# A change to a kernel

A Trainium2 kernel in raw Bass. Each change is traced through the code before it is run; then its result is given, and at the end why.

## The inputs

From the reference program:

~~~python
D_MODEL = 1024
BATCH = 1
SEQ = 256
DEPTH = 2
GRID_W = 64
N_MEM = 256
EPS = 1e-6
POOL_WIDTH = D_MODEL // 2
POOL_GROUPS = 4
POOL_GROUP_W = POOL_WIDTH // POOL_GROUPS
POOL_WINDOWS = (2, 4, 8, 16)
MLA_HEADS = 8
MLA_NOPE = 64
MLA_ROPE = 32
MLA_V = 64
MLA_QK = MLA_NOPE + MLA_ROPE
Q_LORA = D_MODEL // 4
KV_LORA = D_MODEL // 8
ROPE_THETA = 10000.0
Q_BLOCK = 128
W_IN_EVEN = POOL_WIDTH + Q_LORA + KV_LORA + MLA_ROPE
MIX_EVEN = POOL_WIDTH + MLA_HEADS * MLA_V
NA_HEADS = 16
NA_HEAD_DIM = 64
NA_KH = 8
NA_KW = 16
NA_WIDTH = NA_HEADS * NA_HEAD_DIM
MEM_HEADS = 4
MEM_HEAD_DIM = D_MODEL // MEM_HEADS
D_FF = 4 * D_MODEL
N_A = DEPTH // 2
N_B = DEPTH - N_A
D_FF_2 = 2816
D_RNN = 1280
N_GATE_BLOCKS = 5
GATE_BW = D_RNN // N_GATE_BLOCKS
CONV_WIDTH = 4
LRU_C = 8.0
N_HEADS = 16
HEAD_DIM = D_MODEL // N_HEADS
DILATION_PAIRS = ((128, 1), (512, 4), (2048, 16))
N_GROUPS = len(DILATION_PAIRS)
DEEPNORM_ALPHA = float((2 * DEPTH) ** 0.25)
LN_EPS = 1e-5
NEG_INF = -1e30
def setup_inputs(seed=0):
    out = dict(first_inputs(seed))
    for name, value in second_inputs(seed + 1).items():
        if name != "x":
            out[name + "_2"] = value
    return out
def setup_inputs(seed=0):
    import zlib
    import numpy as np
    out = dict(_drawn_inputs(seed))
    spreads = {}
    factors = {'mix_norm_g': 3.968,
     'xattn_norm_g': 8.0,
     'mem_q_g': 8.0,
     'mem_tok_norm_g': 8.0,
     'mem_k_g': 8.0,
     'pool_scale': 4.604,
     'q_lora_g': 8.0,
     'kv_lora_g': 8.0,
     'mla_q_g': 8.0,
     'mla_k_g': 8.0,
     'na_q_g': 8.0,
     'na_k_g': 8.0,
     'na_rpb': 5.233,
     'rg_conv_b_2': 5.529,
     'rg_gate_b_2': 45.699}
    for name, (base, spread) in spreads.items():
        noise = np.random.default_rng([zlib.crc32(name.encode()), seed]).standard_normal(out[name].shape)
        drawn = base * np.exp(spread * noise) if base else spread * noise
        out[name] = __import__('jax').numpy.asarray(drawn.astype(out[name].dtype))
    for name, factor in factors.items():
        out[name] = (out[name] * factor).astype(out[name].dtype)
    return out
~~~

## The kernel

This version passes the check below. Parts that the changes do not touch are left out, as marked.

~~~python
from contextlib import ExitStack
import numpy as np
import concourse.bass as bass
from concourse import mybir
F32 = mybir.dt.float32
F32R = mybir.dt.float32r
ALU = mybir.AluOpType
ACT = mybir.ActivationFunctionType
AX = mybir.AxisListType
P = 128
S = 256
D = 1024
# ... lines 13 to 21 left out
EPS, LN_EPS = 1e-6, 1e-5
FC = 2816 // P
RC = 1280 // P
# ... lines 25 to 30 left out
DVE_RECENTRE = 3
# ... lines 32 to 126 left out
def build(nc, dram, out):
    ctx = ExitStack()
    with ctx:
# ... lines 130 to 148 left out
        pt = ctx.enter_context(nc.psum_tensor("pt", [P, 8, 512], F32))
# ... lines 150 to 198 left out
        eps, lneps = tiny[:, 0:1], tiny[:, 1:2]
# ... lines 200 to 203 left out
        ln_rest, ln_restsq, ln_var, ln_rs = (tiny[:, c:c + 2] for c in (50, 52, 54, 56))
        warm = tiny[:, 16:17]
        ln_shift = scr[:, 512:768]
        ln_rest_wide = scr[:, 0:S]
# ... lines 208 to 344 left out
        rest_wide = sem("rest_wide")
        rest_copied = sem("rest_copied")
        recentred = sem("recentred")
        var_ready = sem("var_ready")
        var_done = sem("var_done")
        ln_root = sem("ln_root")
        ln_inverse = sem("ln_inverse")
        rstd_wide = sem("rstd_wide")
        ln_scaled = sem("ln_scaled")
        ln_out = sem("ln_out")
        dve_step = sem("dve_step")
# ... lines 356 to 421 left out
        def _(pe):
# ... lines 423 to 859 left out
                pr = na_probs(h).rearrange("p (t k) -> p t k", t=2)
                for kt in range(2):
                    for t in range(2):
                        mm = nc.tensor.transpose(pt[:, NA_TURN_BANK[h % 2], kt * S + t * P:kt * S + t * P + P],
                                                 pr[:, t, kt * P:kt * P + P], ident)
                mm.then_inc(probs_turned, 1)
            def na_value(p):
                v = chunks(big, 16, 8)
                pe.wait_ge(turned_copied, h_na + 2 * p + 2)
                pe.wait_ge(act_ready, ACT0["na"] + p - 1)
                for kt in range(2):
                    for c in range(2):
                        at = kt * 1024 + (2 * p + c) * 64
                        mm = nc.tensor.matmul(pt[64 * c:64 * c + 64, NA_OUT_BANK[p % 2], 0:S], v[:, at:at + 64],
                                              na_probs_t(c)[:, kt * S:kt * S + S], start=(kt == 0), stop=(kt == 1))
                mm.then_inc(heads_out, 2)
            def out_o_abreast(k):
                if k == 0:
                    pe.wait_ge(biased, NA_HEADS - 2)
                abreast("out_o", from_act("na"), k, 2,
                        lambda b, hi, lo, kq, start, stop: halves(4 + b, hi, lo, act_both[:, kq], start, stop), False)
            project_tokens("na_v", within=in_values)
            pe.wait_ge(acc_free, ACC0["na_v"] + 4)
            pe.wait_ge(pads_zeroed, 1)
            na_scores(2)
            for p in range(PAIRS):
                na_turn(2 * p)
                na_turn(2 * p + 1)
                if p + 3 < PAIRS:
                    na_scores(p + 3)
                for k in {4: (0,), 5: (1, 2), 6: (3, 4), 7: (5,)}.get(p, ()):
                    out_o_abreast(k)
                na_value(p)
            out_o_abreast(6)
            project("out_o", 8, acts, from_act("na"), begun=7, bank0=4)
            memory_attention(1)
            mlp(1)
            def column_sums(bank, src, start):
                for t in range(2):
                    mm = nc.tensor.matmul(pt[:, bank + t, 0:1], src[:, t * P:t * P + P], ones[:, 0:1],
                                          start=start, stop=not start)
                return mm
            def broadcast_columns(bank, cols):
                for t in range(2):
                    mm = nc.tensor.matmul(pt[:, bank, t * P:t * P + P], cols[:, t:t + 1].broadcast_to([P, P]), ident,
                                          start=True, stop=True)
                return mm
            def into_layer_norm(name, kc, wait_src, n, first_k=0, wide=2, begun=0):
                def each(m):
                    if m.base == FIRST_MEAN - 1:
                        pe.wait_ge(first_sum, (FIRST_MEAN - 1) * (n + 1))
                        nc.tensor.matmul(pt[:, 4, 0:S], minus_mean if kc <= RC else ones, mean_sum, start=True, stop=True
                                         ).then_inc(mean_ready, 1)
                project(name, kc, acts, wait_src, each=each, first_k=first_k, follows=kc > 8,
                        shift=(minus_mean, mean_sum) if kc <= RC else None, wide=wide, begun=begun)
                pe.wait_ge(sq_sum, 6 * (n + 1))
                column_sums(4, spare[:, 0, :], True)
                pe.wait_ge(rest_part, 2 * (n + 1))
                column_sums(6, rest_sum, True)
                pe.wait_ge(acc_free, LN_ACC[n] + DC)
                column_sums(6, y[:, DC - 1, :], False).then_inc(rest_ready, 1)
                pe.wait_ge(lnsq_ready, DC * (n + 1))
# ... lines 922 to 930 stand in the diff
                into_layer_norm(f"fo{l}{f}", FC, from_act(f"fi{l}{f}"), n)
            swiglu(0, 0, "b2", 0)
            u0, m0 = UNIT0["rg"], ACC0["rg"]
            pe.wait_ge(acc_free, m0 - 1)
            first_high("rg", "ln0", False)
            for kq in range(1, DC):
                pe.wait_ge(in_ready, IN0["ln0"] + kq + 1)
                w = slice(kq * P, kq * P + P)
                for j in range(3):
                    mm = three(pt[:, j, 0:S], w_hi[:, (u0 + j) % RING, w], w_lo[:, (u0 + j) % RING, w],
                               in_hi[:, kq, :], in_lo[:, kq, :], False, kq == DC - 1)
                    if kq == DC - 1:
                        mm.then_inc(unit_used, 1)
            for n, (kind, i) in enumerate(RG_ORDER):
                if n < 3:
                    continue
                slot = (u0 + n) % RING
                pe.wait_ge(lo_split, u0 + n + 1)
                if kind == "gate":
                    pe.wait_ge(act_ready, ACT0["conv"] + 2 * i + 2)
                    if i:
                        pe.wait_ge(gate_tanh, 4 * i)
                    for q in range(4):
                        for k in range(2):
                            w = slice((2 * q + k) * P, (2 * q + k) * P + P)
                            mm = three(pt[:, 4 + q, 0:S], w_hi[:, slot, w], w_lo[:, slot, w],
                                       act_hi[:, 2 * i + k, :], act_lo[:, 2 * i + k, :], k == 0, k == 1)
                else:
                    if kind == "y" and 4 <= i < 8:
                        pe.wait_ge(gate_tanh, 2 * RC)
                    else:
                        pe.wait_ge(acc_free, m0 + (i - 3 if kind == "u" else i + 7 if i < 4 else i + 3))
                    b = i % 4 if kind == "u" else rg_bank(i)
                    for k in range(DC):
                        w = slice(k * P, k * P + P)
                        mm = three(pt[:, b, 0:S], w_hi[:, slot, w], w_lo[:, slot, w],
                                   in_hi[:, k, :], in_lo[:, k, :], k == 0, k == DC - 1)
                mm.then_inc(unit_used, 1)
            into_layer_norm("rg_out", RC, from_act("lru", lambda k: k // 2 + 1), 1, first_k=RC)
            swiglu(0, 1, "ln1", 2)
            project("kv_k", 8, ins, from_in("ln2"), follows=True, wide=3, high="ln2")
            project_tokens("kv_v")
            swiglu(1, 0, None, 3)
            project("dq", 8, ins, from_in("ln3"), follows=True, wide=3, whole=True, high="ln3")
            for _ in range(6):
                nc.tensor.matmul(pt[:, 7, 0:S], in_hi[:, 0, 0:P], in_hi[:, 1, :], start=True, stop=True)
            pe.wait_ge(acc_free, ACC0["dq"] + 24)
            def dil_parts(p, c):
                r = slice(64 * c, 64 * c + 64)
                return [(c, g, cols, big[r, 8 * g + p, qs], big[r, 24 + p, keys]) for g in range(3)
                        for cols, keys, qs in ((slice(0, P), slice(0, P), slice(0, P)), (slice(P, TRI), slice(0, S), slice(P, S)))]
            def scored(c, g, cols, q, k):
                mm = nc.tensor.matmul(pt[:, 3 * c + g, cols], q, k, start=True, stop=True)
                if g == 2 and cols.start:
                    mm.then_inc(scores_ready, 1)
            def dil_lead(p):
                if p:
                    pe.wait_ge(max_ready, h0 + 2 * p - 1)
                scored(*dil_parts(p, 0)[0])
            def dil_scores(p):
                first, second = dil_parts(p, 0), dil_parts(p, 1)
                if p:
# ... lines 993 to 1059 left out
        def _(act):
            links = [0]
            def link(ins):
                links[0] += 1
                ins.then_inc(act_step, 1)
                act.wait_ge(act_step, links[0])
            def split(u):
# ... lines 1067 to 1072 left out
                nc.scalar.activation(w_hi[:, u.slot(), w], raw[:, u.slot(), w], ACT.Copy).then_inc(hi_split, 1)
# ... lines 1074 to 1085 left out
            def prepare(name, src):
                for k in range(DC):
                    nc.scalar.activation(in_hi[:, k, :], src[:, k, :], ACT.Copy,
                                         scale=gain(name, k)).then_inc(in_hi_ready, 1)
            def mem_high(n):
                act.wait_ge(mem_landed[n], 16)
                for k in (2 * n, 2 * n + 1):
                    nc.scalar.activation(in_hi[:, k, :], spare[:, k, :], ACT.Copy,
                                         scale=gain("mt", k)).then_inc(in_hi_ready, 1)
            def half_units(part):
                w = slice(512 * part, 512 * part + 512)
                for u in range(2):
                    act.wait_ge(raw_landed[u] if part else half_landed[u], 16)
                    nc.scalar.activation(w_hi[:, u, w], raw[:, u, w], ACT.Copy
# ... lines 1100 to 1103 left out
            def next_input(name):
                def go(m):
                    k = m.base
                    act.wait_ge(acc_free, ACC0[PRODUCER[name]] + k + 1)
                    nc.scalar.activation(in_hi[:, k, :], x[:, k, :], ACT.Copy,
                                         scale=1.0 if name == "b2" else gain(name, k)).then_inc(in_hi_ready, 1)
                return go
            def rms_root(name):
                n = RMS.index(name)
                act.wait_ge(stat_ready, n + 1)
                nc.scalar.activation(root, pt[:, 4, 0:S], ACT.Sqrt, bias=eps, scale=1.0 / D).then_inc(root_ready, 1)
# ... lines 1115 to 1119 left out
            def mem_k_norms(m):
# ... lines 1121 to 1127 left out
                if 1 <= g <= MEM_HEADS:
# ... lines 1129 to 1131 left out
                    nc.scalar.activation(hroot[(g - 1) % 2][:, 0:S], pt[:, 6 + (g - 1) % 2, 0:S], ACT.Sqrt,
                                         bias=eps, scale=1.0 / 256).then_inc(hroot_ready, 1)
# ... lines 1134 to 1137 left out
            def vec_roots(name, width, rows=0):
                act.wait_ge(vec_sum, VEC0[name] + (16 if rows else 8))
                if rows:
                    nc.scalar.activation(all_rstd[0:rows], pt[0:rows, 6, 0:S], ACT.Sqrt, bias=eps[0:rows],
                                         scale=1.0 / width)
                h = MEM_HEADS if rows == 0 else rows
                nc.scalar.activation(q_rstd[:, :, 0:h],
                                     pt[:, 7, 0:2 * HEADS].rearrange("p (t h) -> p t h", t=2)[:, :, 0:h],
                                     ACT.Sqrt, bias=eps, scale=1.0 / width).then_inc(vec_root, 1)
            def attend(name, heads, exps, width, out_of):
                h0 = HEAD0[name]
                for s in range(1, heads + 4):
# ... lines 1150 to 1155 left out
                    if s >= 4:
# ... lines 1157 to 1159 left out
                        nc.scalar.activation(hi, o, ACT.Copy).then_inc(act_hi_ready, 1)
                    if 2 <= s < heads + 2:
# ... lines 1162 to 1165 left out
                        nc.scalar.activation(probs_t(h)[:, 0:width], pt[:, 6, 0:width], ACT.Copy
                                             ).then_inc(turned_copied, 1)
            def exps_plain(h):
                for t in range(2):
                    e = nc.scalar.activation(probs(h)[:, t * S:t * S + S], pt[:, h % 4, t * S:t * S + S], ACT.Exp,
                                             scale=q_rstd[:, t, h:h + 1], bias=nmax[h % 2][:, t:t + 1], accum_out=esum[h % 2][:, t:t + 1])
                return e
            def na_exps(h):
# ... lines 1174 to 1176 left out
                for t in range(2):
                    sums_t = na_sums[h % 4][:, t * NA_KEYS:t * NA_KEYS + NA_KEYS]
                    e = nc.scalar.activation(na_window(h, t), sums_t.rearrange("p (r c) -> p r c", r=GRID_H), ACT.Exp,
                                             bias=na_nmax[h % 4][:, t:t + 1], accum_out=na_esum[h % 4][:, t:t + 1])
                e.then_inc(exp_ready, 1)
            def na_copy(h):
                act.wait_ge(probs_turned, HEAD0["na"] + h + 1)
                act.wait_ge(heads_out, HEAD0["na"] + h // 2 * 2)
                nc.scalar.activation(na_probs_t(h), pt[:, NA_TURN_BANK[h % 2], :], ACT.Copy).then_inc(turned_copied, 1)
            def na_high(p):
                act.wait_ge(heads_out, HEAD0["na"] + 2 * p + 2)
                nc.scalar.activation(grid_rows(act_hi[:, p, :]), na_out(p), ACT.Copy).then_inc(act_hi_ready, 1)
# ... lines 1189 to 1202 left out
            def dil_exps(h):
                v = dil_sums[h % 3]
                act.wait_ge(max_ready, HEAD0["dil"] + h + 1)
                for t, r in ((0, slice(0, P)), (1, slice(P, TRI))):
                    e = nc.scalar.activation(v[:, :, r], v[:, :, r], ACT.Exp, scale=-1.0, bias=dil_nmax[h % 4][:, t:t + 1],
                                             accum_out=dil_esum[h % 8][:, t:t + 1])
                e.then_inc(exp_ready, 1)
            def dil_copy(h):
                act.wait_ge(probs_turned, HEAD0["dil"] + h + 1)
                act.wait_ge(heads_out, HEAD0["dil"] + h // 2)
                nc.scalar.activation(dil_probs_t(h), pt[:, 6, 0:TRI], ACT.Copy).then_inc(turned_copied, 1)
            def dil_attend():
                for s in range(PAIRS + 3):
                    if s >= 3:
                        act.wait_ge(heads_out, HEAD0["dil"] + s - 2)
                        nc.scalar.activation(big[:, 8 + s - 3, :], pt[:, 7, S:2 * S], ACT.Copy).then_inc(dil_wide, 1)
# ... lines 1219 to 1223 left out
                    if s >= 3:
                        act.wait_ge(dil_scaled, s - 2)
                        nc.scalar.activation(act_hi[:, s - 3, :], big[:, s - 3, :], ACT.Copy).then_inc(act_hi_ready, 1)
            act.wait_ge(loaded, 16)
            link(nc.scalar.activation(sp_s, gain("lam", 0, RC), ACT.Abs))
# ... lines 1229 to 1260 left out
            def latents(m):
                if m.base == 0:
                    act.wait_ge(hsum_ready, n + 1)
                    act.wait_ge(head_normed, n)
                    nc.scalar.activation(hroot[0][:, 0:S], pt[:, 6, 0:S], ACT.Sqrt, bias=eps, scale=1.0 / 256)
                    nc.scalar.activation(hroot[0][:, S:2 * S], pt[:, 6, S:2 * S], ACT.Sqrt, bias=eps,
                                         scale=1.0 / 128).then_inc(hroot_ready, 1)
                if m.base == 1:
                    act.wait_ge(head_normed, n + 1)
                    for k in range(3):
                        nc.scalar.activation(act_hi[:, 8 + k, :], big[:, 8 + k, :], ACT.Copy
                                             ).then_inc(act_hi_ready, 1)
            units("in_pool", after=latents)
            def queries(t):
# ... lines 1275 to 1278 left out
                for n in range(2):
                    nc.scalar.activation(q_tok[:, t, 4 * n:4 * n + 4, :],
                                         pt[:, 2 * t + n, 0:384].rearrange("p (h d) -> p h d", h=4), ACT.Copy
# ... lines 1282 to 1296 left out
            nc.scalar.activation(q_rstd, q_rstd, ACT.Sqrt, bias=eps_qk).then_inc(qk_root, 1)
            nc.scalar.activation(warm, eps_qk, ACT.Exp)
            act.wait_ge(mixed, 1)
            nc.scalar.activation(pooled[:, 0:512], pt[:, 6, :], ACT.Copy)
            nc.scalar.activation(pooled[:, 512:1024], pt[:, 7, :], ACT.Copy).then_inc(pool_read, 1)
            def mla_query_dims(p):
                act.wait_ge(queries_turned, p + 1)
                nc.scalar.activation(chunks(big, 4 + 2 * p, 2)[0:MLA_QK], pt[0:MLA_QK, p, :], ACT.Copy,
                                     scale=gain("mlaq", rows=MLA_QK)).then_inc(query_dims, 1)
            def mla_key_dims(p):
                act.wait_ge(keys_turned, p + 1)
                nc.scalar.activation(chunks(big, 12 + 2 * p, 2)[0:MLA_QK], pt[0:MLA_QK, 4 + p % 2, :], ACT.Copy
                                     ).then_inc(key_dims_act, 1)
            def mla_exps(h):
# ... lines 1311 to 1313 left out
                for t in range(2):
                    e = nc.scalar.activation(mla_probs(h)[:, t * S:t * S + S], pt[:, h % 4, t * S:t * S + S], ACT.Exp,
                                             scale=q_rstd[:, t, h:h + 1], bias=na_nmax[h % 4][:, t:t + 1],
                                             accum_out=na_esum[h % 4][:, t:t + 1])
                e.then_inc(exp_ready, 1)
            def mla_copy(h):
                act.wait_ge(probs_turned, HEAD0["mla"] + h + 1)
                act.wait_ge(heads_out, HEAD0["mla"] + h // 2 * 2)
                nc.scalar.activation(mla_probs_t(h), pt[:, 4 + h % 2, :], ACT.Copy).then_inc(turned_copied, 1)
            def mla_high(p):
                act.wait_ge(heads_out, HEAD0["mla"] + 2 * p + 2)
                nc.scalar.activation(act_hi[:, 4 + p, :], mla_out(p), ACT.Copy).then_inc(act_hi_ready, 1)
# ... lines 1326 to 1328 left out
            for g in range(4):
                nc.scalar.activation(act_hi[:, g, :], pt[:, 6 + g // 2, (g % 2) * S:(g % 2) * S + S],
                                     ACT.Copy, scale=gain("ps", g)).then_inc(act_hi_ready, 1)
# ... lines 1332 to 1361 left out
            def queries_after(name, norm, gained=False):
                def go(m):
                    root_at(norm)(m)
                    for c in range(3) if m.base == 3 else [m.base - 1] if m.base > 3 else []:
                        act.wait_ge(acc_free, ACC0[name] + c + 1)
                        vec_square("na" if name == "na_q" else name, c, 0)
                        if gained:
                            act.wait_ge(vec_sq, VEC0[name] + c + 1)
                            nc.scalar.activation(big[:, c, :], big[:, c, :], ACT.Copy, scale=gain(name, c % 2)
# ... lines 1371 to 1378 left out
            def mlp(l):
                for h in range(2):
                    name = f"ff1_{l}{h}"
                    r0 = HALF0[name]
                    def relu_half(m):
                        if not isinstance(m.i, int) or m.base + r0 >= 2:
                            act.wait_ge(relu_ready, m.shift(r0)(-1))
                        nc.scalar.activation(act_c[m.base % 2], pt[:, m.base % 4, S:2 * S], ACT.Copy
# ... lines 1387 to 1399 left out
            def first_units(name, before, after, middle):
                n, u0 = UNITS[name], UNIT0[name]
                for j in range(4):
                    split(Pos(u0 + j + RING))
                    if j == 0:
                        act.wait_ge(unit_used, u0 + 2)
                        before(Pos(0))
                        before(Pos(1))
                        middle()
                    if j == 2:
                        for m in range(2):
                            after(Pos(m))
                            act.wait_ge(unit_used, u0 + m + 3)
                            before(Pos(m + 2))
                after(Pos(2))
                after(Pos(3))
                for k, i in turns(act, n - 4, 4, last=1):
                    for j in range(4):
                        act.wait_ge(unit_used, Pos(u0 + 4 + k + j, i, 4)(1))
                        before(Pos(4 + k + j, i, 4))
                        split(Pos(u0 + 4 + k + j + RING, i, 4))
                        after(Pos(4 + k + j, i, 4))
            memory_attention(0)
            mlp(0)
            def keys_after(m):
                c = m.base + DC - 1
                act.wait_ge(acc_free, ACC0["na_q"] + c + 1)
                vec_square("na", c, 0)
            def values_after(m):
                if m.base == 0:
                    keys_after(Pos(DC))
                if m.base == 2:
                    vec_roots("na", 64, HEADS)
                if m.base == 4:
                    nc.scalar.activation(warm, eps, ACT.Exp)
                if m.base == 5:
                    na_exps(0)
                    na_exps(1)
            units("na_q", after=queries_after("na_q", "mix1"))
            units("na_k", after=keys_after)
            units("na_v", after=values_after, hold=True)
            act.wait_ge(unit_used, UNIT0["na_v"] + 8)
            act.wait_ge(acc_free, ACC0["na_v"] + 2)
            for t in range(2):
                nc.scalar.activation(chunks(big, 16, 8)[:, 1024 * t + 512:1024 * t + 1024], pt[:, 2 + t, :], ACT.Copy,
                                     scale=rcol[:, t:t + 1]).then_inc(acc_free, 1)
            na_attend()
            units("out_o", after=next_input("xa1"))
            memory_attention(1)
            mlp(1)
            def ln_squares(n):
                def square(k):
                    nc.scalar.activation(spare[:, k, :], y[:, k, :], ACT.Square).then_inc(lnsq_ready, 1)
                def after(m):
                    if m.base == 0:
                        nc.scalar.activation(warm, eps, ACT.Sqrt)
                    if m.base == FIRST_MEAN:
                        for k in range(FIRST_MEAN + 1):
                            act.wait_ge(centred, (FIRST_MEAN + 1) * n + k + 1)
                            square(k)
                    if m.base > FIRST_MEAN:
                        act.wait_ge(acc_free, LN_ACC[n] + m.base + 1)
# ... lines 1462 to 1469 stand in the diff
                    return nc.scalar.activation(out[:, k, :], y[:, k, :], ACT.Identity, bias=gain("lnb", n * DC + k))
                for k in range(DC):
                    act.wait_ge(ln_scaled, DC * n + k + 1)
                    if last:
                        shift(x, k).then_inc(ln_out, 1)
                    else:
                        shift(in_hi, k).then_inc(in_hi_ready, 1)
                    if k == 1:
                        split(Pos(held))
                if not last:
                    for k in range(DC):
                        shift(x, k).then_inc(ln_out, 1)
            def swiglu(l, f, n):
                q0 = [(0, 0), (0, 1), (1, 0), (1, 1)].index((l, f)) * FC
                m0 = ACC0[f"fi{l}{f}"]
                a0 = ACT0[f"fi{l}{f}"]
                def half(m):
                    p = Pos(m.base // 2, m.i, m.per // 2)
                    if m.base % 2 == 1:
                        act.wait_ge(act_ready, p.shift(a0)(-1))
                    nc.scalar.activation((act_c if m.base % 2 else act_b)[p.base % 2], pt[:, m.base % 4, S:2 * S],
                                         ACT.Copy).then_inc(half_copied, 1)
                def after(m):
                    p = Pos(m.base // 2, m.i, m.per // 2)
                    if m.base % 2 == 0:
                        act.wait_ge(acc_free, m.shift(m0)(1))
                        nc.scalar.activation(act_a[p.base % 2], act_b[p.base % 2], ACT.Silu).then_inc(silu_ready, 1)
                    else:
                        act.wait_ge(up_ready, p.shift(q0)(1))
                        nc.scalar.activation(act_hi[:, p(), :], act_c[p.base % 2], ACT.Copy).then_inc(act_hi_ready, 1)
                units(f"fi{l}{f}", before=half, after=after)
                units(f"fo{l}{f}", upm=2, after=ln_squares(n), hold=True)
                layer_norm(n, UNIT0[f"fo{l}{f}"] + 15 + RING, last=(l, f) == (1, 1))
            swiglu(0, 0, 0)
            act.wait_ge(const_ready, 3)
            def gates(n):
                if n:
                    act.wait_ge(gate_exp, 2 * n)
                for q in range(2):
                    nc.scalar.activation(act_a[q], pt[:, 4 + q, 0:S], ACT.Tanh, scale=0.5,
                                         bias=halfb[:, 2 * n + q:2 * n + q + 1]).then_inc(gate_tanh, 1)
                for q in range(2):
                    c = 2 * n + q
                    if n:
                        act.wait_ge(gated_in, c - 1)
                    nc.scalar.activation(act_b[q], pt[:, 6 + q, 0:S], ACT.Tanh, scale=0.5,
                                         bias=halfb[:, RC + c:RC + c + 1]).then_inc(gate_tanh, 1)
            def decays(n):
                act.wait_ge(gate_tanh, 4 * n + 2)
                for q in range(2):
                    c = 2 * n + q
                    nc.scalar.activation(big[:, 20 + c, :], act_a[q], ACT.Tanh, scale=half_decay[:, c:c + 1],
                                         bias=half_decay[:, c:c + 1])
                    nc.scalar.activation(lru_a(n)[:, q * S:q * S + S], act_a[q], ACT.Exp, scale=minus_decay[:, c:c + 1],
                                         bias=minus_decay[:, c:c + 1]).then_inc(gate_exp, 1)
            def lru_hi(p):
                act.wait_ge(lru_out, p + 1)
                nc.scalar.activation(act_hi[:, RC + 2 * p:RC + 2 * p + 2, :], big[:, 2 * p:2 * p + 2, :], ACT.Copy
                                     ).then_inc(act_hi_ready, 1)
            def conv_hi(k):
                act.wait_ge(conv_done, k + 1)
                nc.scalar.activation(act_hi[:, k, :], big[:, k, :], ACT.Copy).then_inc(act_hi_ready, 1)
            def lru_roots(first, last):
                for p in range(first, last):
                    act.wait_ge(gate_exp, 2 * p + 2)
                    nc.scalar.activation(chunks(big, 20 + 2 * p, 2), chunks(big, 20 + 2 * p, 2), ACT.Sqrt
# ... lines 1536 to 1540 left out
            for n, (kind, i) in enumerate(RG_ORDER):
# ... lines 1542 to 1547 left out
                if kind == "u":
                    nc.scalar.activation(big[:, i, :], pt[:, i % 4, 0:S], ACT.Identity, bias=gain("cb", i),
# ... lines 1550 to 1570 left out
            act.wait_ge(ln_root, 4)
            act.dma_start(chunks(spare, 0, 8)[:, 0:3 * TRI], dram["dist"]).then_inc(dist_landed, 16)
            def query_half(m):
                nc.scalar.activation(big[:, m(), :], pt[:, m.base % 4, S:2 * S], ACT.Copy).then_inc(half_copied, 1)
# ... lines 1575 to 1580 left out
        def _(dve):
            v = nc.vector
            links = [0]
            def link(ins):
                links[0] += 1
                ins.then_inc(dve_step, 1)
                dve.wait_ge(dve_step, links[0])
            def split(u):
# ... lines 1589 to 1592 left out
                v.tensor_tensor(w_lo[:, u.slot(), w], raw[:, u.slot(), w], w_hi[:, u.slot(), w].bitcast(F32),
                                ALU.subtract).then_inc(lo_split, 1)
# ... lines 1595 to 1610 left out
            def input_low(name, src):
                def go(m):
# ... lines 1613 to 1615 left out
                    if name != "b2":
                        e = v.scalar_tensor_tensor(out=in_lo[:, k, :], in0=src[:, k, :], scalar=gain(name, k),
                                                   in1=hi, op0=ALU.mult, op1=ALU.subtract)
                    else:
                        e = v.tensor_tensor(in_lo[:, k, :], src[:, k, :], hi, ALU.subtract)
# ... lines 1621 to 1625 left out
            def rms_reciprocal(name):
                n = RMS.index(name)
                dve.wait_ge(root_ready, n + 1)
                v.reciprocal(rstd, root).then_inc(rstd_ready, 1)
# ... lines 1630 to 1637 left out
            def add_to_x(bank0=0):
                def go(m):
                    b = bank0 + m.base % 4
                    if m.base < DC - 1:
                        link(v.tensor_tensor(x[:, m(), :], x[:, m(), :], pt[:, b, S:2 * S], ALU.add))
# ... lines 1643 to 1645 left out
            def columns(name, nth):
                dve.wait_ge(cols_ready, nth)
                link(v.tensor_copy(rcol, pt[:, 5, 0:2 * P].rearrange("p (t c) -> p t c", t=2)[:, :, 0]))
            def vec_reciprocal(name, rows=0):
                dve.wait_ge(vec_root, ONCE[name])
                q = q_rstd[:, :, 0:rows if rows else MEM_HEADS]
                e = v.reciprocal(q, q)
                if rows:
                    e = v.reciprocal(all_rstd[0:rows], all_rstd[0:rows])
# ... lines 1655 to 1680 left out
            def mem_k_norms(q):
                g = q - 1
                if 0 <= g < MEM_HEADS:
                    dve.wait_ge(hroot_ready, g + 1)
                    r = hroot[g % 2][:, 0:S]
                    link(v.reciprocal(r, r))
# ... lines 1687 to 1691 left out
            def attend(name, heads, maxes, norms, out_of, first=None):
                h0 = HEAD0[name]
                for s in range(heads + 4):
                    if first:
                        first(s)
                    if 2 <= s < heads + 2:
                        h = s - 2
                        dve.wait_ge(exp_ready, h0 + h + 1)
                        link(v.reciprocal(rsum[h % 2], esum[h % 2]))
# ... lines 1701 to 1704 left out
                    if s >= 4:
# ... lines 1706 to 1708 left out
                        v.tensor_tensor(lo, o, hi.bitcast(F32), ALU.subtract).then_inc(act_ready, 1)
# ... lines 1710 to 1714 left out
            def maxes_plain(h):
                link(v.tensor_reduce(nmax[h % 2], pt[:, h % 4, :].rearrange("p (t k) -> p t k", t=2), AX.X,
# ... lines 1717 to 1730 left out
            def na_norms(h):
                dve.wait_ge(exp_ready, HEAD0["na"] + h + 1)
                v.reciprocal(na_esum[h % 4], na_esum[h % 4]).then_inc(na_inverse, 1)
# ... lines 1734 to 1740 left out
            def na_low(p):
                dve.wait_ge(act_hi_ready, ACT0["na"] + p + 1)
                v.tensor_tensor(grid_rows(act_lo[:, p, :]), na_out(p), grid_rows(act_hi[:, p, :]).bitcast(F32),
                                ALU.subtract).then_inc(act_ready, 1)
# ... lines 1745 to 1767 left out
            def dil_attend():
                for s in range(PAIRS + 4):
# ... lines 1770 to 1773 left out
                    if 2 <= s < PAIRS + 2:
                        for h in (2 * s - 4, 2 * s - 3):
                            dve.wait_ge(exp_ready, HEAD0["dil"] + h + 1)
                            v.reciprocal(dil_esum[h % 8], dil_esum[h % 8]).then_inc(dil_inverse, 1)
# ... lines 1778 to 1780 left out
                    if s >= 4:
                        dve.wait_ge(act_hi_ready, ACT0["dil"] + s - 3)
                        dve.wait_ge(dil_scaled, s - 3)
                        v.tensor_tensor(act_lo[:, s - 4, :], big[:, s - 4, :], act_hi[:, s - 4, :].bitcast(F32), ALU.subtract
# ... lines 1785 to 1791 left out
            v.memset(lneps, LN_EPS).then_inc(const_ready, 1)
            def half_units(part):
                w = slice(512 * part, 512 * part + 512)
                for u in range(2):
                    dve.wait_ge(hi_split if part else half_high, u + 1)
                    v.tensor_tensor(w_lo[:, u, w], raw[:, u, w], w_hi[:, u, w].bitcast(F32), ALU.subtract
# ... lines 1798 to 1813 left out
            def softplus_begun():
                dve.wait_ge(step0, 1)
                link(v.tensor_scalar(sp_s, sp_t, 2.0, None, ALU.add))
                link(v.reciprocal(sp_s, sp_s))
                link(v.tensor_tensor(sp_s, sp_s, sp_t, ALU.mult))
                link(v.tensor_tensor(sp_t, sp_s, sp_s, ALU.mult))
                link(v.tensor_scalar(sp_q, sp_t, 1.0 / 19, None, ALU.mult))
            def softplus_series(terms):
                for n in terms:
                    link(v.scalar_tensor_tensor(out=sp_q, in0=sp_q, scalar=1.0 / n, in1=sp_t, op0=ALU.add, op1=ALU.mult))
            def decays():
                link(v.scalar_tensor_tensor(out=sp_q, in0=sp_q, scalar=1.0, in1=sp_s, op0=ALU.add, op1=ALU.mult))
                link(v.tensor_scalar(sp_t, gain("lam", 0, RC), -1.0, 0.0, ALU.mult, ALU.max))
                link(v.tensor_scalar(sp_q, sp_q, 4.0, None, ALU.mult))
                link(v.scalar_tensor_tensor(out=sp_s, in0=sp_t, scalar=2.0, in1=sp_q, op0=ALU.mult, op1=ALU.add))
# ... lines 1829 to 1874 left out
            def latents(q):
                if q == 0:
                    dve.wait_ge(hroot_ready, n + 1)
                    link(v.reciprocal(hroot[0], hroot[0]))
# ... lines 1879 to 1885 left out
                if q == 1:
                    for k in range(3):
                        dve.wait_ge(act_hi_ready, ACT0["lat"] + k + 1)
                        v.tensor_tensor(act_lo[:, 8 + k, :], big[:, 8 + k, :], act_hi[:, 8 + k, :].bitcast(F32),
                                        ALU.subtract).then_inc(act_ready, 1)
                if q == 2:
# ... lines 1892 to 1899 left out
                    link(v.tensor_tensor(kr_sin[:, :, half:], kr_tok[:, :, 0:half], rope_sin[1][:, :, half:], ALU.mult))
                    v.tensor_reduce(kr_sum, kr_square, AX.X, ALU.add)
                    link(v.tensor_tensor(kr_turned, kr_cos, kr_sin, ALU.add))
# ... lines 1903 to 1916 left out
            link(v.memset(warm, 1.0))
# ... lines 1918 to 1927 left out
            link(v.tensor_tensor(q_sin[:, :, :, half:], ends[:, :, :, 0:half], over_heads(rope_sin[0][:, :, half:]), ALU.mult))
            v.tensor_tensor(ends, q_cos, q_sin, ALU.add).then_inc(q_roped, 1)
            dve.wait_ge(qk_root, 1)
            link(v.reciprocal(q_rstd, q_rstd))
# ... lines 1932 to 1942 left out
            def mla_maxes(h):
                dve.wait_ge(scores_ready, HEAD0["mla"] + h + 1)
                link(v.tensor_reduce(na_nmax[h % 4], pt[:, h % 4, :].rearrange("p (t k) -> p t k", t=2), AX.X, ALU.max,
                                     negate=True))
                v.tensor_tensor(na_nmax[h % 4], na_nmax[h % 4], q_rstd[:, :, h], ALU.mult).then_inc(max_ready, 1)
            def mla_norms(h):
                dve.wait_ge(exp_ready, HEAD0["mla"] + h + 1)
                link(v.reciprocal(rsum[h % 2], na_esum[h % 4]))
# ... lines 1951 to 1954 left out
            def mla_low(p):
                dve.wait_ge(act_hi_ready, ACT0["mla"] + p + 1)
                v.tensor_tensor(act_lo[:, 4 + p, :], mla_out(p), act_hi[:, 4 + p, :].bitcast(F32), ALU.subtract
                                ).then_inc(act_ready, 1)
            def pool_low(g):
                dve.wait_ge(act_hi_ready, ACT0["pool"] + 2 + g // 2 * 2)
                v.scalar_tensor_tensor(out=act_lo[:, g, :], in0=pt[:, 6 + g // 2, (g % 2) * S:(g % 2) * S + S],
                                       scalar=gain("ps", g), in1=act_hi[:, g, :].bitcast(F32),
                                       op0=ALU.mult, op1=ALU.subtract).then_inc(act_ready, 1)
# ... lines 1964 to 2061 left out
                if q == 2:
                    vec_reciprocal("na", HEADS)
                if q == 4:
                    for i in range(4):
                        norm_pair(i, 8, 4 + i, gain("nak"))
                    na_maxes(0)
                    na_maxes(1)
                if q == 5:
                    na_maxes(2)
                    na_maxes(3)
            tokens("na_v", chunks(big, 16, 8), 1024, after_split=after_values, by_dve=1, hold=True)
            na_attend()
            units("out_o", before=add_to_x(4), after=input_low("xa1", x))
            memory_attention(1)
            mlp(1)
            def into_y(n):
                def go(m):
                    b = m.base
                    o = pt[:, b % 4, 0:S]
                    if b == 0 and n:
                        dve.wait_ge(ln_out, DC * n)
                    if b <= FIRST_MEAN:
                        e = v.scalar_tensor_tensor(out=y[:, b, :], in0=x[:, b, :], scalar=ALPHA, in1=o,
                                                   op0=ALU.mult, op1=ALU.add)
                    else:
                        e = v.tensor_tensor(y[:, b, :], y[:, b, :], o, ALU.add)
                    if b < DC - 1:
                        link(e)
                        e = v.tensor_tensor(y[:, b, :], y[:, b, :], pt[:, b % 4, S:2 * S], ALU.add)
                    e.then_inc(acc_free, 1)
                    if b == FIRST_MEAN:
                        dve.wait_ge(mean_ready, n + 1)
                        link(v.tensor_scalar(ln_shift, pt[:, 4, 0:S], -1.0 / (FIRST_MEAN * P), None, ALU.mult))
                        dve.wait_ge(acc_free, LN_ACC[n] + b + 1)
                        for k in range(b + 1):
                            v.tensor_tensor(y[:, k, :], y[:, k, :], ln_shift, ALU.add).then_inc(centred, 1)
                        for k in range(b + 1, DC):
                            e = v.scalar_tensor_tensor(out=y[:, k, :], in0=x[:, k, :], scalar=ALPHA, in1=ln_shift,
                                                       op0=ALU.mult, op1=ALU.add)
                        link(e)
                return go
            def into_y_centred(n, sums=False):
                def go(m):
                    b = m.base
                    if b == 0:
                        dve.wait_ge(ln_out, DC * n)
                    v.scalar_tensor_tensor(out=y[:, b, :], in0=x[:, b, :], scalar=ALPHA, in1=pt[:, b % 4, 0:S],
                                           op0=ALU.mult, op1=ALU.add).then_inc(acc_free, 1)
                    if sums and 0 < b < FIRST_MEAN:
                        dve.wait_ge(acc_free, LN_ACC[n] + b + 1)
                        if b > 1:
                            dve.wait_ge(first_sum, (FIRST_MEAN - 1) * n + b - 1)
                        v.tensor_tensor(mean_sum, y[:, 0, :] if b == 1 else mean_sum, y[:, b, :], ALU.add
                                        ).then_inc(first_sum, 1)
                    if b == FIRST_MEAN:
                        dve.wait_ge(mean_ready, n + 1)
                        dve.wait_ge(acc_free, LN_ACC[n] + b + 1)
                        for k in range(b + 1):
                            v.tensor_tensor(y[:, k, :], y[:, k, :], pt[:, 4, 0:S], ALU.add).then_inc(centred, 1)
                return go
            def layer_norm(n, held, last=False):
                dve.wait_ge(rest_ready, n + 1)
# ... lines 2124 to 2141 stand in the diff
                        v.scalar_tensor_tensor(out=y[:, k, :], in0=y[:, k, :], scalar=gain("lng", n * DC + k),
                                               in1=pt[:, 4, 0:S], op0=ALU.mult, op1=ALU.mult).then_inc(ln_scaled, 1)
                    if k >= 2 and not last:
                        dve.wait_ge(in_hi_ready, IN0[f"ln{n}"] + k - 1)
                        v.scalar_tensor_tensor(out=in_lo[:, k - 2, :], in0=y[:, k - 2, :],
                                               scalar=gain("lnb", n * DC + k - 2), in1=in_hi[:, k - 2, :].bitcast(F32),
                                               op0=ALU.add, op1=ALU.subtract).then_inc(in_ready, 1)
                split(Pos(held))
            def swiglu(l, f, n):
                name = f"fi{l}{f}"
                q0 = [(0, 0), (0, 1), (1, 0), (1, 1)].index((l, f)) * FC
                m0, a0 = ACC0[name], ACT0[name]
                h0 = HALF0[name]
                def halves(m):
                    p = Pos(m.base // 2, m.i, m.per // 2)
                    t = (act_c if m.base % 2 else act_b)[p.base % 2]
                    dve.wait_ge(half_copied, m.shift(h0)(1))
                    v.tensor_tensor(t, pt[:, m.base % 4, 0:S], t, ALU.add).then_inc(acc_free, 1)
                    if m.base % 2 == 1:
                        dve.wait_ge(silu_ready, p.shift(q0)(1))
                        dve.wait_ge(acc_free, m.shift(m0)(1))
                        v.scalar_tensor_tensor(out=t, in0=t, scalar=0.5, in1=act_a[p.base % 2],
                                               op0=ALU.mult, op1=ALU.mult).then_inc(up_ready, 1)
                units(name, before=halves)
                units(f"fo{l}{f}", upm=2, before=into_y(n), hold=True)
                layer_norm(n, UNIT0[f"fo{l}{f}"] + 15 + RING, last=(l, f) == (1, 1))
            v.memset(minus_mean, -1.0 / (FIRST_MEAN * P))
            swiglu(0, 0, 0)
            def conv(k):
                acc, u = pt[:, k % 4, 0:S], big[:, k, :]
                dve.wait_ge(conv0, k + 1)
                for s in (1, 2, 3):
                    e = v.scalar_tensor_tensor(out=u[:, s:S], in0=acc[:, 0:S - s],
                                               scalar=gain("cw", (3 - s) * RC + k), in1=u[:, s:S],
                                               op0=ALU.mult, op1=ALU.add)
                    if s < 3:
                        link(e)
                e.then_inc(conv_done, 1)
                dve.wait_ge(conv_done, k + 1)
                dve.sem_inc(acc_free, 1)
            def gated(n):
                for q in range(2):
                    c = 2 * n + q
                    dve.wait_ge(gate_tanh, 4 * n + 3 + q)
                    dve.wait_ge(act_ready, ACT0["conv"] + c + 1)
                    v.scalar_tensor_tensor(out=big[:, c, :], in0=act_b[q], scalar=1.0, in1=big[:, c, :],
                                           op0=ALU.add, op1=ALU.mult).then_inc(gated_in, 1)
            def one_plus_a(n):
                t = chunks(big, 2 * n, 2)
                dve.wait_ge(gate_exp, 2 * n + 2)
                dve.wait_ge(gated_in, 2 * n + 2)
                v.scalar_tensor_tensor(out=t, in0=lru_a(n), scalar=1.0, in1=t, op0=ALU.add, op1=ALU.mult
                                       ).then_inc(gated_wide, 1)
            def scan(p):
                st = chunks(big, 20 + 2 * p, 2)
                dve.wait_ge(lru_root, p + 1)
                dve.wait_ge(gated_wide, p + 1)
                if p == 1:
                    v.tensor_tensor(st, st, chunks(big, 2 * p, 2), ALU.mult)
                else:
                    dve.wait_ge(scan_input, (0, 2, 3, 4).index(p) + 1)
                link(v.memset(lru_a(p)[:, S:S + 1], 0.0))
                link(v.tensor_tensor_scan(chunks(big, 30 + 2 * p, 2), lru_a(p), chunks(big, 20 + 2 * p, 2), 0.0,
# ... lines 2205 to 2210 left out
            def lru_lo(p):
                dve.wait_ge(act_hi_ready, ACT0["lru"] + p + 1)
                v.tensor_tensor(act_lo[:, RC + 2 * p:RC + 2 * p + 2, :], big[:, 2 * p:2 * p + 2, :],
                                act_hi[:, RC + 2 * p:RC + 2 * p + 2, :].bitcast(F32), ALU.subtract).then_inc(act_ready, 1)
# ... lines 2215 to 2252 left out
        def _(pool):
# ... lines 2254 to 2278 left out
            def relu_square(l, h):
                name = f"ff1_{l}{h}"
                for k, i in turns(pool, 16, 4):
                    for j in range(4):
                        m = Pos(k + j, i, 4)
                        pool.wait_ge(relu_squared, m.shift(HALF0[name])(1))
                        g_.tensor_tensor(act_lo[:, m(), :], act_b[j % 2], act_hi[:, m(), :].bitcast(F32), ALU.subtract
                                         ).then_inc(act_ready, 1)
            def swiglu_lo(l, f):
                name = f"fi{l}{f}"
                for k, i in turns(pool, FC, 2):
                    for j in range(2):
                        m = Pos(k + j, i, 2)
                        pool.wait_ge(act_hi_ready, m.shift(ACT0[name])(1))
                        g_.tensor_tensor(act_lo[:, m(), :], act_c[j % 2], act_hi[:, m(), :].bitcast(F32),
                                         ALU.subtract).then_inc(act_ready, 1)
# ... lines 2295 to 2333 left out
            def norm_sums(n, first=True):
# ... lines 2335 to 2353 left out
                pool.wait_ge(rest_copied, n + 1)
                for k in range(DVE_RECENTRE, DC):
                    g_.tensor_tensor(y[:, k, :], y[:, k, :], ln_rest_wide, ALU.subtract).then_inc(recentred, 1)
            swiglu_lo(0, 0)
            norm_sums(0)
            def conv_lo(k):
                pool.wait_ge(act_hi_ready, ACT0["conv"] + k + 1)
                g_.tensor_tensor(act_lo[:, k, :], big[:, k, :], act_hi[:, k, :].bitcast(F32), ALU.subtract
# ... lines 2362 to 2503 left out
~~~

## The check

Each version is built for the chip and then run in the instruction-level simulator with its race detector on. The run must end, and the outputs must be finite and agree with the reference within bounds. A version can fail by a data race, a semaphore race, a deadlock, NaN or inf, wrong values, a read of memory that it has not written, or a refusal by the build. The simulator fills memory that was never written with NaN and refuses most reads of bytes that still belong to an earlier tile.

## Change 1, to the kernel above

~~~diff
--- before.py
+++ after.py
@@ -922,9 +922,9 @@
                 column_sums(4, spare[:, DC - 1, :], False).then_inc(var_ready, 1)
                 pe.wait_ge(rest_cols, n + 1)
                 broadcast_columns(7, ln_rest).then_inc(rest_wide, 1)
+                pe.wait_ge(ln_root, n + 1)
+                broadcast_columns(4, ln_rs).then_inc(rstd_wide, 1)
                 broadcast_columns(6, ln_rest).then_inc(rest_wide, 1)
-                pe.wait_ge(ln_inverse, n + 1)
-                broadcast_columns(4, ln_rs).then_inc(rstd_wide, 1)
             def swiglu(l, f, source, n):
                 project(f"fi{l}{f}", 8, ins, from_in(source) if source else None, follows=True,
                         wide=2 if source == "b2" else 3, whole=True, high=None if source == "b2" else source)
@@ -1462,8 +1462,8 @@
                         square(m.base)
                 return after
             def layer_norm(n, held, last=False):
-                act.wait_ge(var_done, n + 1)
-                nc.scalar.activation(ln_rs, ln_var, ACT.Sqrt, bias=lneps).then_inc(ln_root, 1)
+                act.wait_ge(ln_inverse, n + 1)
+                nc.scalar.activation(ln_rs, ln_var, ACT.Sqrt).then_inc(ln_root, 1)
                 act.wait_ge(rest_wide, 2 * n + 2)
                 nc.scalar.activation(ln_rest_wide, pt[:, 6, 0:S], ACT.Copy).then_inc(rest_copied, 1)
                 def shift(out, k):
@@ -2124,18 +2124,21 @@
                 v.tensor_scalar(ln_rest, pt[:, 6:8, 0], 1.0 / D, None, ALU.mult).then_inc(rest_cols, 1)
                 dve.wait_ge(rest_cols, n + 1)
                 link(v.tensor_tensor(ln_restsq, ln_rest, ln_rest, ALU.mult))
+                link(v.tensor_scalar(ln_restsq, ln_restsq, LN_EPS, None, ALU.subtract))
                 dve.wait_ge(var_ready, n + 1)
                 v.scalar_tensor_tensor(out=ln_var, in0=pt[:, 4:6, 0], scalar=1.0 / D, in1=ln_restsq,
                                        op0=ALU.mult, op1=ALU.subtract).then_inc(var_done, 1)
+                dve.wait_ge(var_done, n + 1)
+                v.reciprocal(ln_var, ln_var).then_inc(ln_inverse, 1)
+                def recentre(k):
+                    return v.tensor_tensor(y[:, k, :], y[:, k, :], pt[:, 7, 0:S], ALU.subtract)
                 dve.wait_ge(rest_wide, 2 * n + 1)
-                for k in range(DVE_RECENTRE):
-                    if k == 1:
-                        dve.wait_ge(ln_root, n + 1)
-                        v.reciprocal(ln_rs, ln_rs).then_inc(ln_inverse, 1)
-                    e = v.tensor_tensor(y[:, k, :], y[:, k, :], pt[:, 7, 0:S], ALU.subtract)
-                link(e)
+                recentre(0)
+                link(recentre(1))
                 dve.wait_ge(rstd_wide, n + 1)
                 for k in range(DC + 2):
+                    if k == 1:
+                        link(recentre(2))
                     if k < DC:
                         if k >= DVE_RECENTRE:
                             dve.wait_ge(recentred, (DC - DVE_RECENTRE) * n + k - DVE_RECENTRE + 1)
~~~

### Trace

1. The diff, hunk by hunk.
- PE, `into_layer_norm`: the bank 4 broadcast of `ln_rs` now waits on `ln_root` instead of `ln_inverse` and moves ahead of the bank 6 broadcast of `ln_rest`. Touches banks 4 and 6, `rstd_wide`, `rest_wide`.
- ACT, `layer_norm`: the Sqrt waits on `ln_inverse` instead of `var_done` and drops `bias=lneps`. Touches `ln_var`, `ln_rs`, `ln_root`.
- DVE, `layer_norm`: `LN_EPS` is subtracted from `ln_restsq`. The reciprocal moves onto `ln_var`, after `var_done`. `recentre(0)` and `recentre(1)` run before the loop, `recentre(2)` inside it at k == 1. Touches `y[:, 0:3]`, bank 7, `dve_step`.

2. Arithmetic. Before: `ln_var` = E/D − r², `ln_rs` = 1/sqrt(`ln_var` + eps). After: `ln_restsq` = r² − eps, so `ln_var` = E/D − (r² − eps) = var + eps. The reciprocal gives 1/(var + eps), and the Sqrt gives 1/sqrt(var + eps), the same quantity. Is the Sqrt argument positive? It is the reciprocal of the sum the old Sqrt took, so the sign is the same. The Trainium skill, "ScalarE: Activation LUTs", names a VectorE reciprocal followed by a Sqrt as the route to an inverse root.

3. Operand legality. `tensor_scalar(ln_restsq, ln_restsq, LN_EPS, None, ALU.subtract)` is SBUF fp32 [128, 2] at `tiny[:, 52:54]` with an immediate. `reciprocal(ln_var, ln_var)` is SBUF in place at `tiny[:, 54:56]`. The Sqrt without a bias: `lru_roots` opens an `ACT.Sqrt` call whose closing arguments are left out, so it settles nothing. A bias is an immediate or a pointer operand of ACTIVATE, and `ACT.Silu`, `ACT.Square` and `ACT.Abs` are issued here through the same call with none. `recentre` has one PSUM input. No allocation grows.

4. Is there a cycle of waits? Trip n = 0:
- DVE: `rest_ready` ≥ 1, `rest_cols` → 1, two links, `var_ready` ≥ 1, `var_done` → 1, own wait on it, `ln_inverse` → 1.
- ACT: `ln_inverse` ≥ 1, Sqrt, `ln_root` → 1.
- PE: `rest_cols` ≥ 1, bank 7, `rest_wide` → 1; `ln_root` ≥ 1, bank 4, `rstd_wide` → 1; bank 6, `rest_wide` → 2.
- ACT: `rest_wide` ≥ 2, copy, `rest_copied` → 1. Pool: `recentred` → 1..5.
- DVE: `rest_wide` ≥ 1, `rstd_wide` ≥ 1, loop; k = 3 waits `recentred` ≥ 1, k = 7 waits ≥ 5.

`ln_inverse` is raised before any DVE wait on `rest_wide` or `rstd_wide`, and `ln_root` before ACT's wait on `rest_wide`. The chain runs forward only. At n = 1: `ln_inverse` 2, `ln_root` 2, `rest_wide` 3 and 4. At n = 3: 4, 4, 7 and 8, and the later `act.wait_ge(ln_root, 4)` is met.

5. Semaphore ambiguity. `rest_wide` still has two increments per trip from PE, bank 7 then bank 6, now with a wait and the bank 4 matmuls between them. The Trainium skill, "TensorE: Matmul & The Clock Gate", states that matmuls start and end in program order, so 2n+1 means bank 7 and 2n+2 means bank 6. `link` counts its own calls, so the added links keep `dve_step` in step with `links[0]`. `ln_inverse`, `ln_root` and `var_done` keep one increment per trip.

6. Bank 6 overwrite. PE's broadcast into `pt[:, 6, 0:S]` follows DVE's read of `pt[:, 6:8, 0]` through `pe.wait_ge(rest_cols, n + 1)`. It only moved later. ACT's copy out of bank 6 waits for `rest_wide` ≥ 2n+2. During that write DVE touches banks 4 and 7 only, so no bank is shared. The next PE write to bank 6 lies after `in_ready` or in unprinted code; `in_ready` for chunk 1 follows the k = 3 scaling, which waits on `recentred`, itself behind `rest_copied`. That chain is unchanged.

7. Bank 4 overwrite. DVE reads `pt[:, 4:6, 0]` in the `var_done` instruction. PE's write waits on `ln_root`, which follows `ln_inverse`, which follows `dve.wait_ge(var_done, n + 1)`. The read is complete by then. DVE's reads of `pt[:, 4, 0:S]` sit behind `dve.wait_ge(rstd_wide, n + 1)`.

8. The small columns.
- `ln_restsq`: product, link, subtract, link, read. Each read-after-write has a wait.
- `ln_var`: written, `var_done` wait, reciprocal, then ACT reads behind `ln_inverse`. The next trip's write follows `rstd_wide` ≥ n+1 on DVE, which follows `ln_root`.
- `ln_rs`: now written by ACT alone, read by PE behind `ln_root`. The next Sqrt waits on `ln_inverse` n+2, issued after DVE saw `rstd_wide` n+1.
- `ln_rest`: PE's last read is now the bank 6 broadcast, after `rstd_wide`. Can DVE's next write pass it? DVE at k = 3 waits `recentred` ≥ 5n+1, behind `rest_copied`, behind `rest_wide` 2n+2. That closes it.

9. `y` on DVE. The Trainium skill, "VectorE: DVE Perf Modes", warns that consecutive DVE instructions need a semaphore for a read-after-write. The new order is `recentre(0)`, `recentre(1)` with link, scale y0 (k = 0), `recentre(2)` with link, scale y1, scale y2. y1 and y2 are each covered by a link on their own writer. y0 has no increment of its own; it is followed by an intervening instruction and that instruction's completion wait, and the same page lists an intervening DVE op as removing the stale read. `recentre(2)` appears once, at k == 1, so chunks 0 to 2 are each shifted once and chunks 3 to 7 by Pool, matching `DVE_RECENTRE = 3`.

10. The later `recentre(2)`. It writes `y[:, 2, :]`, last read by ACT's square; PE waits `lnsq_ready` ≥ 8(n+1) before `var_ready`, which DVE has waited on. It reads bank 7 later than before. Could PE rewrite bank 7 meanwhile? PE's following work waits on `in_ready` or `in_hi_ready`. `in_hi_ready` for chunk 0 needs only `ln_scaled` 1, but the printed successors write banks 0 to 2 or 0 to 3 first; `project` and `first_high` are left out. Bank 7's printed writers (gates, the six filler matmuls after `dq`) come after projections over all eight chunks. For n = 3 or the last norm, `ln_scaled` for chunk 2 follows the link on `recentre(2)`.

11. The removed block carried `dve.wait_ge(ln_root, n + 1)`. It guarded the reciprocal of `ln_rs`, which is gone; `rstd_wide` now carries that order to DVE. ACT's dropped `var_done` wait is implied by `ln_inverse`.

12. Weighing. No step reaches a fault in the printed lines: values match, waits run forward, counts agree. The riskiest new access is the delayed bank 7 read in `recentre(2)`, closed by `link(recentre(2))` ahead of every `ln_scaled` increment past chunk 0; next is the bias-free Sqrt at build. The version is forecast to pass.

Verdict before the run: it passes the check (chance of passing: 85 in 100).

### Result

The version passed the check. It also gave the right result on a Trainium2 chip.

## Why change 1 passed

A near version failed with a data race:

~~~text
PsumBankConflict: PSUM bank conflict (core 0): Activation READ(pt) and the earlier DVE READ(pt) both use PSUM bank 7, partitions 0-31, and nothing orders them: the earlier instruction is DVE instruction #1038 and engine Activation is only synchronized with DVE instructions through #1035.
Prior Instruction I-16452 : DVE TensorTensor out=[dt.float32@y_set+512:[[2048, 128], [1, 256]]] in=[dt.float32@y_set+512:[[2048, 128], [1, 256]], dt.float32@pt_set+3584:[[4096, 128], [1, 256]]] op=AluOpType.subtract  update:S[dve_step]++1
[cut]
~~~

From that version to this one:

~~~diff
--- before.py
+++ after.py
@@ -925,4 +925,5 @@
                 pe.wait_ge(ln_root, n + 1)
                 broadcast_columns(4, ln_rs).then_inc(rstd_wide, 1)
+                broadcast_columns(6, ln_rest).then_inc(rest_wide, 1)
             def swiglu(l, f, source, n):
                 project(f"fi{l}{f}", 8, ins, from_in(source) if source else None, follows=True,
@@ -1464,6 +1465,6 @@
                 act.wait_ge(ln_inverse, n + 1)
                 nc.scalar.activation(ln_rs, ln_var, ACT.Sqrt).then_inc(ln_root, 1)
-                act.wait_ge(rest_wide, n + 1)
-                nc.scalar.activation(ln_rest_wide, pt[:, 7, 0:S], ACT.Copy).then_inc(rest_copied, 1)
+                act.wait_ge(rest_wide, 2 * n + 2)
+                nc.scalar.activation(ln_rest_wide, pt[:, 6, 0:S], ACT.Copy).then_inc(rest_copied, 1)
                 def shift(out, k):
                     return nc.scalar.activation(out[:, k, :], y[:, k, :], ACT.Identity, bias=gain("lnb", n * DC + k))
@@ -2130,10 +2131,13 @@
                 dve.wait_ge(var_done, n + 1)
                 v.reciprocal(ln_var, ln_var).then_inc(ln_inverse, 1)
-                dve.wait_ge(rest_wide, n + 1)
-                for k in range(DVE_RECENTRE):
-                    e = v.tensor_tensor(y[:, k, :], y[:, k, :], pt[:, 7, 0:S], ALU.subtract)
-                link(e)
+                def recentre(k):
+                    return v.tensor_tensor(y[:, k, :], y[:, k, :], pt[:, 7, 0:S], ALU.subtract)
+                dve.wait_ge(rest_wide, 2 * n + 1)
+                recentre(0)
+                link(recentre(1))
                 dve.wait_ge(rstd_wide, n + 1)
                 for k in range(DC + 2):
+                    if k == 1:
+                        link(recentre(2))
                     if k < DC:
                         if k >= DVE_RECENTRE:
~~~

The exposed place is PSUM bank 7, which holds the broadcast `ln_rest`. DVE reads it in `recentre(0)`, `recentre(1)` and `recentre(2)`, and ACT needs the same values for `ln_rest_wide` in the same stretch. The message above reports two engines on one bank and quadrant, with nothing ordering them, as a conflict, a read against a read included.

This version gives ACT its own copy: `broadcast_columns(6, ln_rest).then_inc(rest_wide, 1)`, `act.wait_ge(rest_wide, 2 * n + 2)`, then a read of `pt[:, 6, 0:S]`. The kernel before the change had the same protection. The change only moves that broadcast behind the bank 4 one and keeps two increments per trip, so 2n+1 still means bank 7 and 2n+2 bank 6.

The near version had no bank 6 broadcast. ACT copied `pt[:, 7, 0:S]` behind `act.wait_ge(rest_wide, n + 1)`, the count that also released DVE's subtractions. The message names both reads in bank 7. The DVE instruction writes `y_set+512`, chunk 2 at 256 elements a chunk, reads `pt_set+3584`, 7 × 512, and raises `dve_step`: the linked last subtraction. ACT was synchronized through #1035, three instructions before #1038, which matches the reciprocal behind `ln_inverse` followed by the three subtractions. ACT's next wait on DVE is `ln_scaled`, raised only after the linked subtraction, and the copy is its only read of PSUM between those two waits.

The trace in hindsight. Steps 4 to 9 closed the moved waits, and step 6 kept ACT on bank 6 while DVE used banks 4 and 7. It did not name bank 6 as what keeps ACT off bank 7.

Step 12 has the order right in "ahead of every `ln_scaled` increment past chunk 0", but that order closes the bank 7 read only in part: PE's next writes lie in `project` and `first_high`, left out, as step 10 said. Step 10's list of bank 7's printed writers is incomplete: the next trip's `column_sums(6, rest_sum, True)` writes banks 6 and 7 and `broadcast_columns(7, ln_rest)` writes bank 7, both after the `project` call in `into_layer_norm`. Step 6 also leaned on unprinted code for the next bank 6 write.

The result settles the bias-free Sqrt, y0 without its own link, and the delayed `recentre(2)`.

To carry over. When a change reorders broadcasts into PSUM or moves their readers, list for each bank which engines touch it in the same stretch, reads included. Two engines reading one bank and quadrant need separate banks (or quadrants) or an order between them, such as a semaphore, and a shared semaphore's counts must still name the right bank.
